# A change to a kernel

A Trainium2 kernel in raw Bass. Each change is traced through the code before it is run; then its result is given, and at the end why.

## The inputs

From the reference program:

~~~python
D_MODEL = 1024
BATCH = 1
SEQ = 256
DEPTH = 1
DEC_BATCH = 8
DEC_SEQ = 16
PAST_LEN = 512
CHUNK = 64
Q_BLOCK = 128
TOK_BLOCK = 128
EPS = 1e-6
H_A = 8
KVH_A = 2
GRP_A = H_A // KVH_A
DH_A = 64
H_IDX = 8
D_IDX = 64
TOPK_MAX = 256
H_B = 4
DK_B = 64
DV_B = 128
ROT_BASE = 10000.0
W_A = H_A * DH_A
W_B = H_B * DV_B
D_MIX = W_A + W_B
SPLIT_SIZES = (H_A * DH_A, KVH_A * DH_A, KVH_A * DH_A, H_IDX * D_IDX, D_IDX, H_IDX,
               H_B * DK_B, H_B * DK_B, H_B * DV_B, W_B)
D_IN = H_A * DH_A + 2 * KVH_A * DH_A + H_IDX * D_IDX + D_IDX + H_IDX + 2 * H_B * DK_B + H_B * DV_B + W_B
N_KEYS = 128
N_EXPERTS = N_KEYS * N_KEYS
PEER_HEADS = 8
PEER_TOPK = 16
D_PKEY = 256
D_PHALF = D_PKEY // 2
kernel_name = 'hybrid_dsa_retention_peer_stream_step'
_drawn_inputs = setup_inputs
def setup_inputs(seed: int = 0) -> dict:
    key = jax.random.key(seed)
    ks = jax.random.split(key, 16)
    def nrm(k, shape, s):
        return jax.random.normal(k, shape, jnp.float32) * s
    return {
        'x_prompt': nrm(ks[0], (BATCH, SEQ, D_MODEL), 1.0),
        'x_sample': nrm(ks[1], (DEC_BATCH, DEC_SEQ, D_MODEL), 1.0),
        'cache_attn_k': nrm(ks[2], (DEPTH, DEC_BATCH, PAST_LEN, KVH_A, DH_A), 1.0),
        'cache_attn_v': nrm(ks[3], (DEPTH, DEC_BATCH, PAST_LEN, KVH_A, DH_A), 1.0),
        'cache_idx_k': nrm(ks[4], (DEPTH, DEC_BATCH, PAST_LEN, D_IDX), 1.0),
        'state_retention': nrm(ks[5], (DEPTH, DEC_BATCH, H_B, DK_B, DV_B), 0.5),
        'ln1_g': 1.0 + nrm(ks[6], (DEPTH, D_MODEL), 0.02),
        'w_in': nrm(ks[7], (DEPTH, D_MODEL, D_IN), D_MODEL ** -0.5),
        'w_out': nrm(ks[8], (DEPTH, D_MIX, D_MODEL), D_MIX ** -0.5),
        'ln2_g': 1.0 + nrm(ks[9], (DEPTH, D_MODEL), 0.02),
        'peer_w_query': nrm(ks[10], (DEPTH, D_MODEL, PEER_HEADS * D_PKEY), D_MODEL ** -0.5),
        'peer_keys1': nrm(ks[11], (DEPTH, N_KEYS, D_PHALF), D_PHALF ** -0.5),
        'peer_keys2': nrm(ks[12], (DEPTH, N_KEYS, D_PHALF), D_PHALF ** -0.5),
        'peer_u': nrm(ks[13], (DEPTH, N_EXPERTS, D_MODEL), D_MODEL ** -0.5),
        'peer_v': nrm(ks[14], (DEPTH, N_EXPERTS, D_MODEL), PEER_HEADS ** -0.5),
        'ln_final_g': 1.0 + nrm(ks[15], (D_MODEL,), 0.02),
    }
def setup_inputs(seed=0):
    import zlib
    import numpy as np
    out = dict(_drawn_inputs(seed))
    spreads = {}
    factors = {}
    for name, (base, spread) in spreads.items():
        noise = np.random.default_rng([zlib.crc32(name.encode()), seed]).standard_normal(out[name].shape)
        drawn = base * np.exp(spread * noise) if base else spread * noise
        out[name] = jnp.asarray(drawn.astype(out[name].dtype))
    for name, factor in factors.items():
        out[name] = (out[name] * factor).astype(out[name].dtype)
    return out
~~~

## The kernel

This version passes the check below. Parts that the changes do not touch are left out, as marked.

~~~python
from contextlib import ExitStack
import numpy as np
import concourse.bass as bass
from concourse import mybir
F32 = mybir.dt.float32
BF16 = mybir.dt.bfloat16
U32 = mybir.dt.uint32
ALU = mybir.AluOpType
ACT = mybir.ActivationFunctionType
AX = mybir.AxisListType
P = 128
D = 1024
KC = D // P
TILES = 3
NTOK = TILES * P
STREAMS, STEPS, PAST = 8, 16, 512
HA, KVH, GRP, DH = 8, 2, 4, 64
HI = 8
HB, DK, DV = 4, 64, 128
# ... lines 20 to 23 left out
HP, KP, NK = 8, 16, 128
UNITS = TILES * HP
G = 8
RING = 2
EPS = 1e-6
# ... lines 29 to 32 left out
def constants():
# ... lines 34 to 51 left out
    half = (t // STEPS % 2)[None, :] == (t[:, None] // DK)
# ... lines 53 to 64 left out
def build(nc, a, o):
    with ExitStack() as ctx:
        def sb(name, shape, dt=F32):
            return ctx.enter_context(nc.sbuf_tensor(name, shape, dt))
        def sem(name):
            return ctx.enter_context(nc.semaphore(name))
# ... lines 71 to 85 left out
        sumsq, ms, rstd = sb("sumsq", [P, 9]), sb("ms", [P, 9]), sb("rstd", [P, 9])
# ... lines 87 to 91 left out
        below, gsum, rgsum, euler = sb("below", [P, KP]), sb("gsum", [P, 1]), sb("rgsum", [P, 1]), sb("euler", [P, 1])
# ... lines 93 to 97 left out
        ps = ctx.enter_context(nc.psum_tensor("ps", [P, 8, 512], F32))
        psf = ps[:, :, :].rearrange("p b n -> p (b n)")
# ... lines 100 to 102 left out
        def at(region, off, n):
            return region[:, off:off + n]
# ... lines 105 to 108 left out
        B = wtf[:, SLOT:3 * SLOT]
# ... lines 110 to 139 left out
        g2b = at(keep, 0, D)
# ... lines 141 to 145 left out
        relu1 = at(B, 5888, 1024).rearrange("p (b n) -> p b n", b=2)
# ... lines 147 to 180 left out
        qzb = at(B, 3712, D).rearrange("p (b k g t) -> p b k g t", b=STREAMS, k=KVH, g=GRP)
# ... lines 182 to 185 left out
        h2 = at(work, 0, D)
        h2r = [masks[:, :].rearrange("p (j n) -> p j n", j=2), at(B, 0, 2 * D).rearrange("p (j n) -> p j n", j=2)]
        h2T = at(work, 1024, D).rearrange("p (c t) -> p c t", c=KC)
# ... lines 189 to 192 left out
        hot = at(work, 2688, 512).rearrange("p (e k r) -> p e k r", e=2, k=KP)
        diag = at(work, 3200, G * 64).rearrange("p (s n) -> p s n", s=G)
        spread = at(work, 3712, 2 * 2 * KP).rearrange("p (j e k) -> p j e k", j=2, e=2)
        flat = at(work, 3776, 2 * KP).rearrange("p (e k) -> p e k", e=2)
# ... lines 197 to 199 left out
        best = at(work, 4032, KP)
        besti = at(work, 4048, KP).bitcast(U32)
        rank = at(work, 4064, 32).bitcast(U32).rearrange("p (e k) -> p e k", e=2)
        rankf = at(work, 4096, 32).rearrange("p (e k) -> p e k", e=2)
# ... lines 204 to 209 stand in the diff
            if k == 0:
                return slot(at(rowf, SLOT, SLOT))
            return slot(wt[:, 0 if k < 7 else k - 4, :])
# ... lines 213 to 216 left out
        w_in = {n: sem("w_" + n) for n in ("kv", "qi", "qa", "vb", "qkb", "gb", "out0", "out1", "out2", "out3")}
        q_in = [sem(f"q_in{i}") for i in range(4)]
        x_in = [sem(f"x_in{t}") for t in range(TILES)]
        x_again = [sem(f"x_again{t}") for t in range(TILES)]
        g1_in, ident_in, small_in, keys_in = (sem(n) for n in ("g1_in", "ident_in", "small_in", "keys_in"))
        cs_again, dm_again, s0_in, ret_in, gf_in = (sem(n) for n in ("cs_again", "dm_again", "s0_in", "ret_in", "gf_in"))
        cki_in = [sem(f"cki_in{i}") for i in range(4)]
        ckv_in = [sem(f"ckv_in{i}") for i in range(4)]
        dup_ps, h2r_set, h2r_in = sem("dup_ps"), sem("h2r_set"), sem("h2r_in")
# ... lines 226 to 231 stand in the diff
        vb_ps, vb_sb, qk_ps, rotated, gb_ps, gb_sb = (sem(n) for n in ("vb_ps", "vb_sb", "qk_ps", "rotated", "gb_ps", "gb_sb"))
        kt_ps, kt_sb, w_ps, wz_zero, wz_set = (sem(n) for n in ("kt_ps", "kt_sb", "w_ps", "wz_zero", "wz_set"))
        dots, relued, summed, scored, biased = (sem(n) for n in ("dots", "relued", "summed", "scored", "biased"))
        sc_ps, smax, expd, pscaled, pt_ps, pt_sb, pv_ps, pv_sb = (sem(n) for n in (
            "sc_ps", "smax", "expd", "pscaled", "pt_ps", "pt_sb", "pv_ps", "pv_sb"))
        rt_ps, rt_sb, s_ps, s_masked, kdec = (sem(n) for n in ("rt_ps", "rt_sb", "s_ps", "s_masked", "kdec"))
        o_ps, o_norm, o_var, o_rstd, sp_ps, sp_sb, ss_ps, ss_sb = (sem(n) for n in (
            "o_ps", "o_norm", "o_var", "o_rstd", "sp_ps", "sp_sb", "ss_ps", "ss_sb"))
        q_twice, qz_zero, qz_set, qz_used, kz_set = (sem(n) for n in ("q_twice", "qz_zero", "qz_set", "qz_used", "kz_set"))
        qzb_zero, qzb_set, sel_set = sem("qzb_zero"), sem("qzb_set"), sem("sel_set")
        mt_ps, mt_sb, wout = sem("mt_ps"), sem("mt_sb"), sem("wout")
        h2t_ps, h2t_act, h2t_dve = sem("h2t_ps"), sem("h2t_act"), sem("h2t_dve")
        q_ps, q_sb, sc2_ps, topped, best_set, gexp, chosen, spread_ps, picked = (sem(n) for n in (
            "q_ps", "q_sb", "sc2_ps", "topped", "best_set", "gexp", "chosen", "spread_ps", "picked"))
        dotted, gelued, weighed, diagd, acc, y_init, y_read, y_out = (sem(n) for n in (
            "dotted", "gelued", "weighed", "diagd", "acc", "y_init", "y_read", "y_out"))
        landed = [sem(f"landed{s}") for s in range(G)]
        chain = sem("dve_chain")
# ... lines 250 to 252 left out
        H2_STAT, Y_STAT = (3, 4, 6), (5, 7, 8)
        ATT2 = 154
        Y_BANK = (6, 6, 0)
        Q_LOADS = (0, 1, 2, 3, 2, 1, 0, 1, 2, 3)
# ... lines 257 to 263 stand in the diff
            return q_at(u) + (3 if u == 2 else 5 if u in HURRIED else 11)
        def scores_at(u):
            return {2: 10, 3: 24, 4: 34, 16: 232, 17: 248}.get(u, 16 * u - 34)
# ... lines 267 to 273 stand in the diff
        def spread_psum(u):
            return ps[:, 5 if u else 4, 256:320]
        def own(u):
            return slice(u % RING * KP, (u % RING + 1) * KP)
        class Clock:
            now = -1
            def until(self, n):
                while self.now < n:
                    yield
# ... lines 283 to 288 left out
        def _(sp):
            sp.dma_start(x[:, 0, :], a["x"][0]).then_inc(x_in[0], 16)
            sp.dma_start(g1b, a["ln1_g"].partition_broadcast(P)).then_inc(g1_in, 16)
# ... lines 292 to 303 left out
            sp.dma_start(g2b, a["ln2_g"].partition_broadcast(P)).then_inc(keys_in, 16)
            for e in range(2):
                sp.dma_start(at(rowf, (2 + e) * SLOT, SLOT), a[f"w_out{e}"]).then_inc(w_in[f"out{e}"], 16)
            def load_q(k):
                if k == 1:
                    sp.wait_ge(qa_ps, 3)
                elif 0 < k < 7:
                    sp.wait_ge(q_ps, [u for u in range(UNITS) if q_load(u) < k][-1] + 1)
                dst = wt[:, 0 if k < 7 else k - 4, :] if k else at(rowf, SLOT, SLOT)
                sp.dma_start(dst, a[f"w_q{Q_LOADS[k]}"]).then_inc(q_in[max(0, k - 6)], 16)
            load_q(0)
            sp.wait_ge(kv_sb, TILES)
            for t in range(TILES):
                for k, (c0, c1) in enumerate(((0, P), (P, 2 * P), (2 * P, 2 * P + DH))):
                    sp.dma_start(o["kv"][t][k], kvnat[t][:, c0:c1]).then_inc(kv_out, 16)
            sp.wait_ge(hready, TILES + 1)
            for q in range(2):
                for j in range(2):
                    sp.dma_start(h2r[0][64 * q:64 * q + 64, j, :], h2[64 * j:64 * j + 64, :]).then_inc(h2r_in, 16)
            load_q(1)
# ... lines 324 to 327 left out
            load_q(2)
# ... lines 329 to 331 left out
            load_q(3)
# ... lines 333 to 345 left out
            load_q(4)
# ... lines 347 to 353 left out
            load_q(5)
            sp.wait_ge(mt_ps, TILES)
            load_ckv(2)
            load_ckv(3)
            for b in range(4, STREAMS):
                sp.wait_ge(pv_ps, ATT[2] + b - 3)
                load_ckv(b)
                if b == 4:
                    load_q(6)
            sp.wait_ge(pv_ps, ATT[2] + STREAMS)
# ... lines 364 to 379 stand in the diff
            sp.wait_ge(y_done, 16 * 4)
        @block.gpsimd
        def _(pool):
            def take_rstd(n):
                pool.wait_ge(msd, n + 1)
                pool.tensor_tensor(rstd[:, n:n + 1], ms[:, n:n + 1], half4[:, 0:1], ALU.pow).then_inc(rsd, 1)
# ... lines 386 to 391 left out
            for n in range(TILES):
                take_rstd(n)
            pool.wait_ge(kv_ps, TILES)
# ... lines 395 to 398 left out
            take_rstd(H2_STAT[0])
            def gate_exp(u):
                pool.wait_ge(best_set, u + 1)
                pool.tensor_tensor(ebest[:, u % 2, :], euler[:, 0:1].broadcast_to([P, KP]), below[:], ALU.pow).then_inc(gexp, 1)
            gate_exp(0)
            gates_after = {gate_after(u): u for u in range(1, UNITS)}
            def gather(n):
                s = n % G
                if n % KP == 0:
                    pool.wait_ge(picked, n // KP + 1)
# ... lines 409 to 412 left out
                if n >= G:
                    pool.wait_ge(acc, (n - G) // 2 + 1)
                pool.indirect_dma_start(row[s], None, a["uv"], bass.IndirectOffsetOnAxis(
                    ap=ids[:, own(n // KP).start + n % KP:own(n // KP).start + n % KP + 1], axis=0)).then_inc(landed[s], 16)
            for n in range(UNITS * KP):
# ... lines 418 to 425 left out
                if n == 81:
                    take_rstd(H2_STAT[1])
# ... lines 428 to 432 left out
                if n == 140:
                    take_rstd(Y_STAT[0])
                if n == 142:
                    pool.wait_ge(ss_ps, 1)
# ... lines 437 to 442 stand in the diff
        @block.tensor
        def _(pe):
            def mm(out, lhsT, rhs, start=True, stop=True):
                return nc.tensor.matmul(out, lhsT, rhs, start=start, stop=stop)
# ... lines 447 to 450 left out
            def norm_t(t):
                pe.wait_ge(hready, t + 1)
# ... lines 453 to 470 left out
            def index_queries(t, bank, j0, j1):
                for j in range(j0, j1):
                    for c in range(KC):
                        last = mm(ps[:, bank, j * P:(j + 1) * P], w_qi[:, c, j * P:(j + 1) * P], hT(t, c), c == 0, c == KC - 1)
                if j1 == 4:
                    last.then_inc(qi_ps, 1)
# ... lines 477 to 497 left out
            pe.wait_ge(kv_sb, TILES)
# ... lines 499 to 513 left out
            for b in range(2):
                pe.wait_ge(relued, b + 1)
# ... lines 516 to 542 left out
            for j in range(8):
                last = tr(psf[:, j * P:(j + 1) * P], prob0[:, j, :])
# ... lines 545 to 579 left out
                for c in range(4, KC):
                    out_part(0, e, c)
            def later_qa(j):
# ... lines 583 to 589 stand in the diff
                last.then_inc(dots, 1)
            def sums_1(b):
                pe.wait_ge(relued, DOTS[1] + b + 1)
                for g in range(2):
                    i = 2 * b + g
                    last = mm(ps[:, 3, 0:256], wz[:, i * P:(i + 1) * P], relu1[:, b % 2, g * 256:(g + 1) * 256], i == 0, i == 7)
                last.then_inc(summed, 1)
            def twice(t, i, bank):
                j, e = divmod(i, 2)
                r = slice(64 * j, 64 * j + 64)
                mm(ps[:, bank, :], pair[r, :], h2[r, e * 512:(e + 1) * 512]).then_inc(dup_ps, 1)
            SCORES1 = ((1, 2), (0, 3))
            def scores_1(c):
# ... lines 603 to 608 left out
                for g in range(2):
                    for k in range(KVH):
                        r = slice(64 * k, 64 * k + 64)
# ... lines 612 to 618 stand in the diff
                if t == 2:
                    pe.wait_ge(pv_sb, ATT[2] + STREAMS)
                for c in range(KC):
                    last = tr(ps[:, 3 * (c // 4), (c % 4) * P:(c % 4 + 1) * P], h2[:, c * P:(c + 1) * P])
                last.then_inc(h2t_ps, 1)
            def query_part(u, part):
                t, h = divmod(u, HP)
# ... lines 626 to 639 left out
                for c in (c0, c0 + 1):
                    last = mm(q_psum[:, e * P:(e + 1) * P], w_q(q_load(u))[:, c, col:col + P], h2T[:, c, :], c == 0, c == KC - 1)
                if part == 7:
                    last.then_inc(q_ps, 1)
            def query(u):
                for part in range(8):
                    query_part(u, part)
            def query_scores(u):
                if u == 0:
                    pe.wait_ge(keys_in, 32)
                if u >= 1:
                    pe.wait_ge(topped, u)
                if u >= 2:
                    pe.wait_ge(picked, u if u - 1 in AHEAD else u - 1)
                pe.wait_ge(q_sb, u + 1)
                for e in range(2):
                    last = mm(sc_psum[:, e * P:(e + 1) * P], qT[:, u % 2, e, :], keysT[:, e, :])
                last.then_inc(sc2_ps, 1)
            def spread_out(u):
                pe.wait_ge(chosen, u + 1)
                if u == 0:
                    pe.wait_ge(q_sb, 1)
                elif u not in AHEAD:
                    pe.wait_ge(topped, min(u + 2, UNITS))
                mm(spread_psum(u), pair[:], spread.rearrange("p j e k -> p (j e k)")).then_inc(spread_ps, 1)
            def y_start(t):
                if t == 1:
                    pe.wait_ge(y_read, 1)
                if t == 2:
                    pe.wait_ge(h2r_set, 8)
                pe.wait_ge(x1_done, 2 * t + 2)
                for e in range(2):
                    last = mm(ps[:, Y_BANK[t] + e, :], ident[:], x[:, t, e * 512:(e + 1) * 512], True, False)
                last.then_inc(y_init, 1)
# ... lines 674 to 703 stand in the diff
            pe.wait_ge(qi_sb, 3)
            y_start(0)
            add_experts(0)
# ... lines 707 to 714 left out
            def next_queries():
                for u in range(2, UNITS):
                    yield from until(q_at(u))
                    for part in range(8):
                        query_part(u, part)
                        if part == 7 or part == 3 and u > 3 or part % 2 and u not in HURRIED:
                            yield
            def next_scores():
                for u in range(2, UNITS):
                    yield from until(scores_at(u))
                    query_scores(u)
            def next_spreads():
                for u in range(1, UNITS):
                    yield from until(spread_at(u))
                    spread_out(u)
            PROJECTIONS = ((14, "qkb", 1, 3), (24, "vb", 1, 3), (30, "vb", 2, 2),
                           (36, "gb", 1, 3), (42, "qkb", 2, 2), (48, "gb", 2, 3))
            def projections():
                for start, name, t, bank in PROJECTIONS:
# ... lines 734 to 745 left out
                    if start == 48:
                        pe.wait_ge(gb_sb, 2)
# ... lines 748 to 812 left out
            def retention_2():
                pe.wait_ge(q_twice, 2)
                pe.wait_ge(scored, 3)
                pe.wait_ge(h2r_set, 4)
# ... lines 817 to 859 left out
            def own_sums_2():
                pe.wait_ge(cached, 1)
                for b in range(2):
                    pe.wait_ge(relued, OWN + b + 1)
# ... lines 864 to 866 left out
            def dots_2(b):
                if b == 0:
                    pe.wait_ge(mt_sb, 2)
                    pe.wait_ge(gb_sb, 3)
                if b >= 2:
                    pe.wait_ge(relued, CACHE + b - 1)
# ... lines 873 to 875 left out
            def sums_2(b):
                if b == 0:
                    pe.wait_ge(wz_set, 3)
                pe.wait_ge(relued, CACHE + b + 1)
# ... lines 880 to 919 left out
            def twice_1():
                for i in range(4):
                    yield from until(84 + 4 * i)
                    pe.wait_ge(x1_done, 4)
                    if i > 0:
                        pe.wait_ge(h2r_set, i)
# ... lines 926 to 949 left out
            def later_background():
# ... lines 951 to 977 left out
                twice(2, 0, 0)
                twice(2, 1, 1)
# ... lines 980 to 985 stand in the diff
                    y_start(n // (HP * KP))
                if n > 4:
                    add_experts(n, n % (HP * KP) == HP * KP - 2)
                clock.tick(n, *gens)
        @block.scalar
        def _(act):
            def A(*args, **kw):
                return nc.scalar.activation(*args, **kw)
            def copy(out, in_):
                return A(out, in_, ACT.Copy)
            def bank4(bank):
                return ps[:, bank, :].rearrange("p (c t) -> p c t", c=4)
            def first_square(t):
                act.wait_ge(x_in[t], 16)
                A(hnat[:, t % 2, :], x[:, t, :], ACT.Square, accum_out=sumsq[:, t:t + 1]).then_inc(sqd, 1)
            def first_take(t):
                act.wait_ge(ht_ps, t + 1)
                dst = hT12[:, 0:4, (t - 1) * P:t * P] if t else hT0[:, 0:4, :]
                copy(dst, bank4(2 * (t % 2))).then_inc(ht_act, 1)
# ... lines 1005 to 1010 left out
            for t in range(TILES):
                act.wait_ge(kv_ps, t + 1)
                copy(kvnat[t], ps[:, 6 + t % 2, 0:NKV]).then_inc(kv_sb, 1)
            def index_queries(t, dst, bank):
                act.wait_ge(qi_ps, t + 1)
                for e in range(2):
                    ins = copy(dst[:, :, e::2, :].rearrange("p g j t -> p j g t"),
                               ps[64 * e:64 * e + 64, bank, :].rearrange("p (j g t) -> p j g t", j=4, g=8))
                return ins
            index_queries(0, qiT0[0:64, :, :, :], 4).then_inc(qi_sb, 1)
            for b in range(2):
                act.wait_ge(dots, b + 1)
                A(relu0[:, b * 512:(b + 1) * 512], ps[:, b, :], ACT.Relu).then_inc(relued, 1)
            act.wait_ge(qa_ps, 1)
            copy(qaT0, ps[:, 7, :].rearrange("p (g t) -> p g t", g=GRP)).then_inc(qa_sb, 1)
            act.wait_ge(rt_ps, 1)
            copy(qT0, ps[:, 2, 0:256].rearrange("p (s t) -> p s t", s=2))
            copy(kT0, ps[:, 2, 256:512].rearrange("p (s t) -> p s t", s=2)).then_inc(rt_sb, 1)
            act.wait_ge(smax, 1)
            for j in range(8):
                ins = A(prob0[:, j, :], ps[:, j // 4, j % 4 * P:(j % 4 + 1) * P], ACT.Exp,
                        bias=negmax[:, j:j + 1], scale=DH ** -0.5, accum_out=esum[:, j:j + 1])
            ins.then_inc(expd, 1)
            act.wait_ge(vb_ps, 1)
            copy(vb0, ps[:, 6, :]).then_inc(vb_sb, 1)
            act.wait_ge(pt_ps, 1)
            copy(probT0, psf[:, 0:8 * P]).then_inc(pt_sb, 1)
            act.wait_ge(pv_ps, 1)
            copy(mixT0[:, 0:4, :], bank4(5)).then_inc(pv_sb, 1)
            act.wait_ge(gb_ps, 1)
            A(gs0, ps[:, 7, :], ACT.Silu).then_inc(gb_sb, 1)
            act.wait_ge(mt_ps, 1)
            copy(mixT0[:, 4:8, :], bank4(3)).then_inc(mt_sb, 1)
            def square(n, src, scratch):
                A(scratch, src, ACT.Square, accum_out=sumsq[:, n:n + 1]).then_inc(sqd, 1)
            def h2_take(t):
                act.wait_ge(h2t_ps, t + 1)
                if t > 0:
                    act.wait_ge(q_ps, t * HP)
                copy(h2T[:, 0:4, :], bank4(0)).then_inc(h2t_act, 1)
            def take_q(u):
                act.wait_ge(q_ps, u + 1)
                if u >= 2:
                    act.wait_ge(sc2_ps, u - 1)
                copy(qT[:, u % 2, :, :], q_psum.rearrange("p (e t) -> p e t", e=2)).then_inc(q_sb, 1)
            def later_qi():
                index_queries(2, qiT2[64:128, :, :, :], 7)
                for e in range(2):
                    ins = copy(qiT2[0:64, 0::2, e::2, :].rearrange("p g j t -> p j g t"),
                               ps[64 * e:64 * e + 64, 7, :].rearrange("p (j g t) -> p j g t", j=4, g=8)[:, :, 0::2, :])
                ins.then_inc(qi_sb, 1)
            def relu_1(b):
# ... lines 1063 to 1069 stand in the diff
            def later_qa(b):
                act.wait_ge(qa_ps, b + 2)
                for t in range(2):
                    ins = copy(qaT[t + 1][:, 2 * b:2 * b + 2, :],
                               ps[:, 3 * b, :].rearrange("p (j t s) -> p t j s", j=2, t=2)[:, t, :, :])
                ins.then_inc(qa_sb, 1)
            def exps_1(c):
                act.wait_ge(smax, ATT[1] + c + 1)
                banks = ((1, 2), (0, 3))[c]
                for j in range(4):
                    ins = A(prob1[:, c, j, :], ps[:, banks[j // 2], j % 2 * 256:(j % 2 + 1) * 256], ACT.Exp,
# ... lines 1081 to 1090 stand in the diff
            relu_1(3)
            later_qi()
            take_q(1)
            clock = Clock()
            until = clock.until
            def weigh(n):
                s = n % G
                act.wait_ge(dotted, n + 1)
                A(zact[:, s:s + 1], zdot[:, s:s + 1], ACT.Gelu).then_inc(gelued, 1)
                act.wait_ge(gelued, n + 1)
                g = own(n // KP).start + n % KP
                A(wgt[:, s:s + 1], zact[:, s:s + 1], ACT.Copy, scale=gates[:, g:g + 1]).then_inc(weighed, 1)
                act.wait_ge(weighed, n + 1)
                A(diag[:, s, :], pair[:, 0:64], ACT.Copy, scale=wgt[:, s:s + 1]).then_inc(diagd, 1)
            def next_queries():
                for u in range(2, UNITS):
                    yield from until(take_at(u))
                    take_q(u)
            def natural():
                for start, dst, t, bank, s, done, func in ((33, vb, 1, 3, vb_ps, vb_sb, ACT.Copy), (39, vb, 2, 2, vb_ps, vb_sb, ACT.Copy),
                                                           (45, gs, 1, 3, gb_ps, gb_sb, ACT.Silu), (57, gs, 2, 3, gb_ps, gb_sb, ACT.Silu)):
                    yield from until(start)
                    act.wait_ge(s, t + 1)
                    A(dst[t], ps[:, bank, :], func).then_inc(done, 1)
            def prob_t1(c):
                for half, bank in enumerate((1, 2) if c == 0 else (0, 2)):
                    act.wait_ge(pt_ps, PT[1] + 2 * c + half + 1)
                    copy(probT1[:, half, :, :], bank4(bank)).then_inc(pt_sb, 1)
            def values_1(c):
                act.wait_ge(pv_ps, ATT[1] + c + 1)
                copy(mixT[:, 2 * c:2 * c + 2, :], ps[:, 1 + c, 0:256].rearrange("p (g t) -> p g t", g=2)).then_inc(pv_sb, 1)
            def mix_take(t):
                act.wait_ge(mt_ps, t + 1)
                copy(mixT[:, 4:8, :], bank4(0)).then_inc(mt_sb, 1)
            def own_relu_2(b):
                act.wait_ge(dots, OWN + b + 1)
                act.wait_ge(summed, CACHE + STREAMS)
                A(relu2[:, b, :], ps[:, 3 * b, :], ACT.Relu).then_inc(relued, 1)
            def relu_2(b):
# ... lines 1130 to 1132 left out
                A(relu2[:, b % 2, :], ps[:, 3 * (b % 2), :], ACT.Relu).then_inc(relued, 1)
            def exp_2(b):
# ... lines 1135 to 1137 left out
                A(prob2[:, b % 2, :], psf[:, 0:640], ACT.Exp, bias=negmax[:, 0:1], scale=DH ** -0.5,
                  accum_out=esum[:, 0:1]).then_inc(expd, 1)
            def prob_t2(b):
# ... lines 1141 to 1143 left out
                copy(probT2, psf[:, 1024:1024 + 640]).then_inc(pt_sb, 1)
# ... lines 1145 to 1151 left out
            def background():
# ... lines 1153 to 1164 left out
                copy(rT1, bank4(0)).then_inc(rt_sb, 1)
# ... lines 1166 to 1183 left out
                copy(score2[:, 0:512], ps[:, 2, :]).then_inc(cached, 1)
# ... lines 1185 to 1195 left out
                for b in range(2):
                    copy(rotq2[:, :, b, :, :], rot[2][:, 0:HB, :, :]).then_inc(q_twice, 1)
                yield from until(105)
                act.wait_ge(rt_ps, 3)
                copy(qTd, bank4(0)).then_inc(rt_sb, 1)
                act.wait_ge(rt_ps, 4)
                copy(kTs, ps[:, 1, 0:256].rearrange("p (s t) -> p s t", s=2)).then_inc(rt_sb, 1)
# ... lines 1203 to 1205 left out
                for q in range(4):
                    for e in range(2):
                        for h in range(HB):
                            col = (2 + 2 * q + e) * HB + h
                            ins = A(kz[q][:, h, e, :], rot[2][:, HB + h, :, :].rearrange("p e d -> p (e d)"), ACT.Copy,
                                    scale=kd[:, col:col + 1])
# ... lines 1212 to 1216 left out
                for h in range(HB):
                    A(s0[:, :, h, :], ps[:, 0:4, h * P:(h + 1) * P], ACT.Copy, scale=float(np.exp(STEPS * LG[h]))).then_inc(ss_sb, 1)
# ... lines 1219 to 1224 left out
                for k in range(KVH):
                    r = slice(64 * k, 64 * k + 64)
                    copy(qzb[r, :, k, :, :], qaT[2][r, :, :].rearrange("p g (b t) -> p b g t", b=STREAMS)).then_inc(qzb_set, 1)
                    yield
                copy(selb, ident_bf[:].rearrange("p (b a t) -> p b a t", b=STREAMS, a=1).broadcast_to(
# ... lines 1230 to 1242 left out
                square(H2_STAT[2], x[:, 2, :], h2)
                yield from until(ATT2 + 69)
                h2_take(2)
# ... lines 1246 to 1251 stand in the diff
            def y_square(t):
                act.wait_ge(y_read, t + 1)
                square(Y_STAT[t], x[:, t, :], h2r[t % 2][:, 0, :])
# ... lines 1255 to 1261 left out
            for n in range(UNITS * KP):
                t = n // (HP * KP)
                if n > 5:
                    weigh(n)
                if n == t * HP * KP + 1 and t > 0:
                    y_take(t - 1)
# ... lines 1268 to 1275 stand in the diff
            count = {}
            def then(ins, s=chain):
                key = s.name
                count[key] = count.get(key, 0) + 1
                ins.then_inc(s, 1)
                dve.wait_ge(s, count[key])
            def bank4(bank):
                return ps[:, bank, :].rearrange("p (c t) -> p c t", c=4)
            def mean_square(n):
                dve.wait_ge(sqd, n + 1)
                then(V.tensor_scalar(ms[:, n:n + 1], sumsq[:, n:n + 1], 1.0 / D, EPS, ALU.mult, ALU.add), msd)
            def normed(out, n, t, gain, s):
                dve.wait_ge(rsd, n + 1)
                then(V.scalar_tensor_tensor(out, x[:, t, :], rstd[:, n:n + 1], gain, ALU.mult, ALU.mult), s)
            def set_weights(dst, c0=0, bank=2):
                then(V.tensor_tensor(
                    dst.rearrange("p (g s) -> p g s", s=144)[:, :, 0:STEPS],
                    ps[:, bank, c0:c0 + P].rearrange("p (g s) -> p g s", g=8),
                    m16[:].rearrange("p (a s) -> p a s", a=1).broadcast_to([P, 8, STEPS]), ALU.mult), wz_set)
# ... lines 1295 to 1302 left out
            def set_bias(bias, score):
                then(V.tensor_scalar(bias, score, -3.36e38, OFF, ALU.is_gt, ALU.mult), biased)
            def row_max(step, src, c, w):
# ... lines 1306 to 1312 left out
                then(V.tensor_scalar(negmax[:, c:c + w], rowmax[:, c:c + w], -(DH ** -0.5), None, ALU.mult), smax)
            def scale_probs(step, prob, c, w):
# ... lines 1315 to 1317 left out
                then(V.tensor_tensor(prob, prob, resum[:, c:c + w].rearrange("p (j a) -> p j a", a=1).broadcast_to(shape), ALU.mult), pscaled)
# ... lines 1319 to 1346 left out
            def o_normed(t, bank):
# ... lines 1348 to 1352 left out
                dve.wait_ge(gb_sb, t + 1)
                then(V.tensor_tensor(mixnat[t], mixnat[t], gs[t], ALU.mult), o_norm)
            def add_mix(t, e):
                dve.wait_ge(wout, 2 * t + e + 1)
                if t > 0:
                    dve.wait_ge(x_again[t], 16)
                half = x[:, t, e * 512:(e + 1) * 512]
                then(V.tensor_tensor(half, ps[:, (4 + e, 1, 1 + e)[t], :], half, ALU.add), x1_done)
            def h2_take(t):
                dve.wait_ge(h2t_ps, t + 1)
                if t > 0:
                    dve.wait_ge(q_ps, t * HP)
                then(V.tensor_copy(h2T[:, 4:8, :], bank4(3)), h2t_dve)
# ... lines 1366 to 1388 left out
            def top16_pairs(u):
                then(V.tensor_copy(topf, topi))
                c4 = cand.rearrange("p (i j) -> p i j", i=KP)
                then(V.tensor_tensor(c4, top[:, 0, :].rearrange("p (i a) -> p i a", a=1).broadcast_to([P, KP, KP]),
                                     top[:, 1:2, :].broadcast_to([P, KP, KP]), ALU.add))
                yield
                if u >= 1:
                    dve.wait_ge(gexp, u)
                then(V.max(out=best[:, 0:8], in_=cand))
# ... lines 1398 to 1404 stand in the diff
                yield
            def top16_ids(u):
                V.tensor_scalar(rank[:, 0, :], besti, 4, None, ALU.logical_shift_right)
# ... lines 1408 to 1410 left out
                for e in range(2):
                    ins = (V.tensor_tensor(hot[:, e, :, :], rankf[:, e, :].rearrange("p (k a) -> p k a", a=1).broadcast_to([P, KP, KP]),
                                         iota[:].rearrange("p (a r) -> p a r", a=1).broadcast_to([P, KP, KP]), ALU.is_equal))
                then(ins)
                yield
                then(V.tensor_tensor(hot, hot, topf.rearrange("p e (a r) -> p e a r", a=1).broadcast_to([P, 2, KP, KP]), ALU.mult))
                yield
                then(V.tensor_reduce(half_id, hot, AX.X, ALU.add))
                yield
                dve.wait_ge(gexp, u + 1)
                then(V.tensor_reduce(gsum[:], ebest[:, u % 2, :], AX.X, ALU.add))
                then(V.reciprocal(rgsum[:], gsum[:]))
                V.tensor_scalar(flat[:, 1, :], ebest[:, u % 2, :], rgsum[:], None, ALU.mult)
                then(V.scalar_tensor_tensor(flat[:, 0, :], half_id[:, 0, :], float(NK), half_id[:, 1, :], ALU.mult, ALU.add))
                yield
                for j in range(2):
                    ins = V.tensor_scalar(spread[:, j, :, :], flat, side[:, j:j + 1], None, ALU.mult)
                then(ins, chosen)
            def spread_take(u):
                dve.wait_ge(spread_ps, u + 1)
                for q in range(2):
                    r = slice(64 * q, 64 * q + 64)
# ... lines 1433 to 1443 left out
            def first_norm(t):
                mean_square(t)
                if t == 0:
                    dve.wait_ge(g1_in, 16)
                normed(hnat[:, t % 2, :], t, t, g1b, hready)
# ... lines 1449 to 1473 left out
            then(V.tensor_tensor(score0, ps[:, 3, 0:P], bar[:, 0:P], ALU.add), scored)
# ... lines 1475 to 1482 left out
            for e in range(2):
                ins = V.tensor_tensor(am0[:, e::2, :], ps[:, 3 + e, 0:2 * P].rearrange("p (h i) -> p h i", h=2),
                                      dmask_a[:, e::2, 0:P], ALU.mult)
            then(ins, s_masked)
            decayed(kdn0, 0)
# ... lines 1488 to 1502 stand in the diff
            then(V.tensor_copy(score1[:, 0:P], ps[:, 3, 0:P]))
            then(V.tensor_tensor(score1[:, P:2 * P], ps[:, 3, P:2 * P], bar[:, 0:P], ALU.add), scored)
# ... lines 1505 to 1510 left out
            def next_top16():
                yield from until(3)
                for i, _ in enumerate(top16(1)):
                    if i % 4 == 3:
                        yield
# ... lines 1516 to 1526 stand in the diff
                row_max(1, [ps[:, b, :].rearrange("p (j n) -> p j n", j=2) for b in (1, 2)], 0, 4)
                yield from until(10)
# ... lines 1529 to 1533 left out
            def retention_1():
# ... lines 1535 to 1540 left out
                for e in range(2):
                    ins = V.tensor_tensor(am1[:, e::2, :], ps[:, e, :].rearrange("p (h i) -> p h i", h=2),
                                          dmask_b[:, e::2, :], ALU.mult)
# ... lines 1544 to 1559 left out
                add_mix(1, 0)
                yield from until(72)
                add_mix(1, 1)
                yield from until(75)
                mean_square(H2_STAT[1])
                yield from until(78)
                normed(h2, H2_STAT[1], 1, g2b, hready)
                yield from until(82)
                h2_take(1)
# ... lines 1569 to 1595 left out
            def index_2():
                yield from until(92)
                dve.wait_ge(summed, OWN + 2)
                then(V.tensor_tensor(own2, ps[:, 2, 0:P], bar[:, P:2 * P], ALU.add), scored)
# ... lines 1600 to 1609 left out
                then(V.tensor_scalar(own2[:, 0:STEPS], score2[:, 512:528], -3.36e38, OFF, ALU.is_gt, ALU.mult))
                then(V.tensor_tensor(bias2[:, 512:640].rearrange("p (b t) -> p b t", b=STREAMS),
                                     own2[:, 0:STEPS].rearrange("p (b t) -> p b t", b=1).broadcast_to([P, STREAMS, STEPS]),
                                     bar[:, P:2 * P].rearrange("p (b t) -> p b t", b=STREAMS), ALU.add))
                set_bias(bias2[:, 0:512], score2[:, 0:512])
            def attend_2():
                for b in range(STREAMS):
                    yield from until(ATT2 + 4 + 6 * b)
                    row_max(ATT[2] + b, [psf[:, 0:640].rearrange("p (j n) -> p j n", j=1)], 0, 1)
# ... lines 1619 to 1621 left out
                add_mix(2, 0)
                yield from until(ATT2 + 60)
                add_mix(2, 1)
                yield from until(ATT2 + 63)
                mean_square(H2_STAT[2])
                yield from until(ATT2 + 65)
                normed(h2, H2_STAT[2], 2, g2b, hready)
                yield from until(ATT2 + 69)
                h2_take(2)
# ... lines 1631 to 1633 left out
                yield from until(101)
                yield from retention_2()
                yield from attend_2()
# ... lines 1637 to 1648 stand in the diff
                t, s = n // (HP * KP), n % G
                if n == 0:
                    dve.wait_ge(h2r_in, 16 * 4)
                elif n % (HP * KP) == 0:
                    dve.wait_ge(h2r_set, 4 * t)
                dve.wait_ge(landed[s], (n // G + 1) * 16)
# ... lines 1655 to 1666 stand in the diff
    from concourse.bass_utils import run_bass_kernel_spmd
    def chunked(w):
        return w.reshape(KC, P, -1).transpose(1, 0, 2).reshape(P, -1)
# ... lines 1670 to 1676 left out
    rows_out = np.concatenate([qcols, np.arange(HA * DH, D)])
    arrays = {
        "x": np.concatenate([np.asarray(x_prompt).reshape(2, P, D), np.asarray(x_sample).reshape(1, P, D)]),
        "ln1_g": np.asarray(ln1_g)[0], "ln2_g": np.asarray(ln2_g)[0], "ln_final_g": np.asarray(ln_final_g),
# ... lines 1681 to 1700 left out
    shapes = {"y": (TILES, P, D), "k": (TILES, P, P), "v": (TILES, P, P), "ki": (TILES, P, DH),
              "state_p": (P, 2, DV), "state_s": (2, DK, 4, HB, DV)}
    outs = {k: nc.dram_tensor(f"out_{k}", s, F32, kind="ExternalOutput").ap() for k, s in shapes.items()}
    outs["kv"] = [[outs["k"][t], outs["v"][t], outs["ki"][t]] for t in range(TILES)]
# ... lines 1705 to 1714 left out
~~~

## The check

Each version is built for the chip and then run in the instruction-level simulator with its race detector on. The run must end, and the outputs must be finite and agree with the reference within bounds. A version can fail by a data race, a semaphore race, a deadlock, NaN or inf, wrong values, a read of memory that it has not written, or a refusal by the build. The simulator fills memory that was never written with NaN and refuses most reads of bytes that still belong to an earlier tile.

## Change 1, to the kernel above

~~~diff
--- before.py
+++ after.py
@@ -204,6 +204,7 @@
         half_id = at(work, 3840, 32).rearrange("p (e k) -> p e k", e=2)
         ebest = at(work, 3808, 2 * KP).rearrange("p (b k) -> p b k", b=2)
         gfb = g2b
+        ones = at(B, 3712, P)[0:1, :]
         def slot(region):
             return region.rearrange("p (c n) -> p c n", c=KC)
         def w_q(k):
@@ -226,6 +227,9 @@
         blank, warmed, half_set = sem("blank"), sem("warmed"), sem("half_set")
         kv_out, sp_out, ss_out, y_done = sem("kv_out"), sem("sp_out"), sem("ss_out"), sem("y_done")
         sqd, msd, rsd, hready, x1_done = (sem(n) for n in ("squares", "mean_square", "rstd", "h_ready", "x1_done"))
+        gained = sem("x_gained")
+        y_half, y_last = sem("y_half"), sem("y_last")
+        ones_set, gf_ps, gf_set = sem("ones_set"), sem("gf_ps"), sem("gf_set")
         cached = sem("cache_scores")
         ht_ps, ht_act, ht_dve = sem("ht_ps"), sem("ht_act"), sem("ht_dve")
         kv_ps, kv_sb, qi_ps, qi_sb, qa_ps, qa_sb = (sem(n) for n in ("kv_ps", "kv_sb", "qi_ps", "qi_sb", "qa_ps", "qa_sb"))
@@ -257,7 +261,7 @@
         def q_load(u):
             t, h = divmod(u, HP)
             return (0, 3, 6)[t] + h // 2
-        AHEAD, HURRIED, FAST = (1, 2, 15, 16), (2, 3, 8, 16), (2, 3, 16)
+        AHEAD, HURRIED, FAST = (1, 2, 15, 16), (2, 3, 8, 16), (2, 3, 16, 17, 18)
         def q_at(u):
             return {2: 8, 3: 10, 4: 20, 8: 88, 16: 224, 17: 230}.get(u, 16 * u - 48)
         def take_at(u):
@@ -267,7 +271,7 @@
         def top16_at(u):
             return scores_at(u) + 3
         def gate_after(u):
-            return top16_at(u) + (9 if u in FAST else 10 if u == 17 else 13) if u > 1 else 9
+            return top16_at(u) + (9 if u in FAST else 13) if u > 1 else 11
         def spread_at(u):
             return {1: 6, 2: 22, 15: 228, 16: 244}.get(u, 16 * u - 10)
         q_psum, sc_psum = ps[:, 4, 0:256], ps[:, 5, 0:256]
@@ -364,16 +368,19 @@
             sp.dma_start(x[:, 2, :], a["x"][2]).then_inc(x_again[2], 16)
             load_q(7)
             sp.wait_ge(hready, 2 * TILES)
-            sp.dma_start(gfb, a["ln_final_g"].partition_broadcast(P)).then_inc(gf_in, 16)
+            sp.dma_start(gfb[0:1, :], a["ln_final_g"].partition_broadcast(1)).then_inc(gf_in, 16)
             sp.wait_ge(wout, 2 * TILES)
             load_q(8)
+            load_q(9)
             sp.wait_ge(y_out, 1)
             sp.dma_start(o["y"][0], x[:, 0, :]).then_inc(y_done, 16)
-            load_q(9)
             sp.wait_ge(y_out, 2)
             sp.dma_start(o["y"][1], x[:, 1, :]).then_inc(y_done, 16)
             for e in range(2):
-                sp.wait_ge(y_out, 3 + e)
+                if e == 0:
+                    sp.wait_ge(y_out, 3)
+                else:
+                    sp.wait_ge(y_last, 1)
                 sp.dma_start(o["y"][2][:, e * 512:(e + 1) * 512], x[:, 2, e * 512:(e + 1) * 512]).then_inc(y_done, 16)
             sp.wait_ge(sp_out, 16)
             sp.wait_ge(ss_out, 16)
@@ -437,6 +444,7 @@
                     pool.memset(qzb, 0.0).then_inc(qzb_zero, 1)
                 if n == 223:
                     take_rstd(H2_STAT[2])
+                    pool.memset(ones, 1.0).then_inc(ones_set, 1)
                 if n == 268:
                     take_rstd(Y_STAT[1])
             take_rstd(Y_STAT[2])
@@ -583,7 +591,7 @@
                 last = flipped(ps[:, 3 * (j // 2), j % 2 * 256:(j % 2 + 1) * 256], w_qa, j, hT12)
                 if j % 2:
                     last.then_inc(qa_ps, 1)
-            DOTS1 = (1, 2, 7, 0)
+            DOTS1 = (1, 2, 0, 1)
             def dots_1(b):
                 for g in range(2):
                     last = mm(ps[:, DOTS1[b], g * 256:(g + 1) * 256], qiT1[0:DH, 2 * b + g, :, :], kiw[0:DH, :])
@@ -612,7 +620,11 @@
                         last = mm(ps[:, SCORES1[c][k], g * 256:(g + 1) * 256], qaT[1][r, 2 * c + g, :], kaT01[r, :], False, g == 1)
                 last.then_inc(sc_ps, 1)
             def h2_t(t):
-                pe.wait_ge(hready, TILES + t + 1)
+                if t == 0:
+                    pe.wait_ge(gained, 2)
+                    pe.wait_ge(sqd, H2_STAT[0] + 1)
+                else:
+                    pe.wait_ge(hready, TILES + t + 1)
                 if t == 1:
                     pe.wait_ge(gb_sb, 3)
                     pe.wait_ge(mt_sb, 2)
@@ -674,30 +686,34 @@
             def add_experts(n, stop=False):
                 pe.wait_ge(diagd, n + 2)
                 for e in range(2):
+                    if e == 1 and n == UNITS * KP - 2:
+                        last.then_inc(y_half, 1)
                     for j in range(2):
                         s = (n + j) % G
                         last = mm(ps[64 * j:64 * j + 64, Y_BANK[n // (HP * KP)] + e, :], diag[:, s, :], row[s][:, D + e * 512:D + (e + 1) * 512], False, stop)
                 last.then_inc(acc, 1)
             mm(ps[:, 2, 0:P], e8[64:64 + HI, :], kiw[64:64 + HI, P:2 * P]).then_inc(w_ps, 1)
-            index_queries(1, 6, 0, 3)
+            index_queries(1, 6, 0, 1)
             h2_t(0)
+            index_queries(1, 6, 1, 2)
+            query(0)
+            index_queries(1, 6, 2, 3)
+            query_scores(0)
             index_queries(1, 6, 3, 4)
-            query(0)
+            pe.wait_ge(gb_sb, 1)
+            index_queries(2, 7, 0, 1)
             pe.wait_ge(qi_sb, 2)
             pe.wait_ge(wz_set, 2)
             dots_1(0)
             dots_1(1)
-            query_scores(0)
-            pe.wait_ge(gb_sb, 1)
             dots_1(2)
+            sums_1(0)
             dots_1(3)
-            sums_1(0)
             sums_1(1)
+            spread_out(0)
             sums_1(2)
             sums_1(3)
-            index_queries(2, 7, 0, 2)
-            spread_out(0)
-            index_queries(2, 7, 2, 4)
+            index_queries(2, 7, 1, 4)
             query(1)
             later_qa(0)
             query_scores(1)
@@ -980,6 +996,13 @@
                 yield
                 twice(2, 2, 2)
                 twice(2, 3, 3)
+                yield from until(242)
+                pe.wait_ge(h2r_set, 12)
+                pe.wait_ge(ones_set, 1)
+                pe.wait_ge(gf_in, 16)
+                for e in range(2):
+                    last = mm(ps[:, 2 + e, :], ones, gfb[0:1, e * 512:(e + 1) * 512])
+                last.then_inc(gf_ps, 1)
             gens = (next_spreads(), next_scores(), next_queries(), background(), later_background(), index_2(), twice_1(), projections())
             for n in range(0, UNITS * KP, 2):
                 if n > 0 and n % (HP * KP) == 0:
@@ -1063,7 +1086,7 @@
                 act.wait_ge(dots, DOTS[1] + b + 1)
                 if b >= 2:
                     act.wait_ge(summed, DOTS[1] + b - 1)
-                A(relu1[:, b % 2, :], ps[:, (1, 2, 7, 0)[b], :], ACT.Relu).then_inc(relued, 1)
+                A(relu1[:, b % 2, :], ps[:, (1, 2, 0, 1)[b], :], ACT.Relu).then_inc(relued, 1)
             def twice(t, i, bank):
                 act.wait_ge(dup_ps, 4 * t + i - 3)
                 copy(h2r[t % 2][:, i // 2, i % 2 * 512:(i % 2 + 1) * 512], ps[:, bank, :]).then_inc(h2r_set, 1)
@@ -1081,10 +1104,10 @@
                             bias=negmax[:, 4 * c + j:4 * c + j + 1], scale=DH ** -0.5, accum_out=esum[:, 4 * c + j:4 * c + j + 1])
                 ins.then_inc(expd, 1)
             act.wait_ge(x1_done, 2)
-            square(H2_STAT[0], x[:, 0, :], h2)
+            square(H2_STAT[0], x[:, 0, :], h2T.rearrange("p c t -> p (c t)"))
             h2_take(0)
+            take_q(0)
             index_queries(1, qiT1[0:64, :, :, :], 6).then_inc(qi_sb, 1)
-            take_q(0)
             relu_1(0)
             relu_1(1)
             relu_1(2)
@@ -1246,6 +1269,9 @@
                 for i in range(4):
                     yield from until(ATT2 + 78 + i)
                     twice(2, i, i)
+                yield from until(247)
+                act.wait_ge(gf_ps, 1)
+                copy(gfb, psf[:, 1024:2048]).then_inc(gf_set, 1)
             def y_take(t):
                 act.wait_ge(acc, (t + 1) * HP * KP // 2)
                 copy(x[:, t, :], psf[:, 6 * 512:8 * 512]).then_inc(y_read, 1)
@@ -1268,8 +1294,14 @@
                 clock.tick(n, *gens)
                 if n == t * HP * KP + 3 and t > 0:
                     y_square(t - 1)
+            act.wait_ge(y_half, 1)
+            A(h2r[0][:, 1, 0:512], ps[:, 0, :], ACT.Square, scale=D ** -0.5, accum_out=sumsq[:, 0:1])
             act.wait_ge(acc, UNITS * KP // 2)
-            square(Y_STAT[2], psf[:, 0:D], h2r[0][:, 0, :])
+            A(h2r[0][:, 1, 512:D], ps[:, 1, :], ACT.Square, scale=D ** -0.5,
+              accum_out=sumsq[:, Y_STAT[2]:Y_STAT[2] + 1]).then_inc(sqd, 1)
+            act.wait_ge(rsd, Y_STAT[2] + 1)
+            act.wait_ge(gained, 4)
+            A(x[:, 2, 512:D], x[:, 2, 512:D], ACT.Copy, scale=rstd[:, Y_STAT[2]:Y_STAT[2] + 1]).then_inc(y_last, 1)
         @block.vector
         def _(dve):
             V = nc.vector
@@ -1398,7 +1430,11 @@
                 then(V.match_replace(out=cand2, in_to_replace=best[:, 0:8], in_values=cand, imm_value=TAKEN))
                 yield
                 then(V.max(out=best[:, 8:16], in_=cand2))
-                then(V.tensor_scalar(below[:], best, best[:, 0:1], None, ALU.subtract), best_set)
+                if u < HP:
+                    then(V.tensor_scalar(below[:], best, best[:, 0:1], rstd[:, H2_STAT[0]:H2_STAT[0] + 1],
+                                         ALU.subtract, ALU.mult), best_set)
+                else:
+                    then(V.tensor_scalar(below[:], best, best[:, 0:1], None, ALU.subtract), best_set)
                 yield
                 V.max_index(besti[:, 0:8], best[:, 0:8], cand)
                 then(V.max_index(besti[:, 8:16], best[:, 8:16], cand2))
@@ -1488,15 +1524,18 @@
             dve.wait_ge(o_ps, 1)
             o_stats(0, 2)
             o_normed(0, 2)
-            add_mix(0, 0)
-            add_mix(0, 1)
             dve.wait_ge(keys_in, 32)
+            for e in range(2):
+                add_mix(0, e)
+                half = slice(e * 512, (e + 1) * 512)
+                then(V.tensor_tensor(h2[:, half], x[:, 0, half], g2b[:, half], ALU.mult), gained)
+            h2_take(0)
             mean_square(H2_STAT[0])
-            normed(h2, H2_STAT[0], 0, g2b, hready)
+            dve.wait_ge(rsd, H2_STAT[0] + 1)
+            then(V.tensor_scalar(h2, h2, rstd[:, H2_STAT[0]:H2_STAT[0] + 1], None, ALU.mult), hready)
             dve.wait_ge(w_ps, 2)
             dve.wait_ge(wz_zero, 2)
             set_weights(wz)
-            h2_take(0)
             whole(top16(0))
             spread_take(0)
             dve.wait_ge(summed, CACHE)
@@ -1516,11 +1555,11 @@
                 for u in range(2, UNITS):
                     yield from until(top16_at(u))
                     for i, _ in enumerate(top16(u)):
-                        if u not in FAST + (17,) or u in FAST and i % 2 or u == 17 and i % 3:
+                        if u not in FAST or i % 2:
                             yield
             def next_spreads():
                 for u in range(1, UNITS):
-                    yield from until(spread_at(u) + (4 if u in (1, 17) else 3))
+                    yield from until(spread_at(u) + (3 if u > 1 else 4))
                     spread_take(u)
             def attention_1():
                 yield from until(8)
@@ -1637,12 +1676,12 @@
             def finals():
                 yield from until(134)
                 mean_square(Y_STAT[0])
-                yield from until(230)
-                dve.wait_ge(gf_in, 16)
-                normed(x[:, 0, :], Y_STAT[0], 0, gfb, y_out)
                 yield from until(262)
                 mean_square(Y_STAT[1])
-                yield from until(272)
+                yield from until(276)
+                dve.wait_ge(gf_set, 1)
+                normed(x[:, 0, :], Y_STAT[0], 0, gfb, y_out)
+                yield from until(282)
                 normed(x[:, 1, :], Y_STAT[1], 1, gfb, y_out)
             gens = (next_spreads(), next_top16(), background(), index_2(), finals())
             for n in range(UNITS * KP):
@@ -1655,12 +1694,17 @@
                 V.tensor_tensor_reduce(row[s][:, 0:D], row[s][:, 0:D], h2r[t % 2][:, n % 2, :], 1.0, 0.0, ALU.mult, ALU.add,
                                        zdot[:, s:s + 1]).then_inc(dotted, 1)
                 clock.tick(n, *gens)
-            mean_square(Y_STAT[2])
+            for e in range(2):
+                if e == 0:
+                    dve.wait_ge(y_half, 1)
+                else:
+                    dve.wait_ge(acc, UNITS * KP // 2)
+                then(V.tensor_tensor(x[:, 2, e * 512:(e + 1) * 512], ps[:, e, :], gfb[:, e * 512:(e + 1) * 512], ALU.mult), gained)
+            dve.wait_ge(sqd, Y_STAT[2] + 1)
+            then(V.tensor_scalar(ms[:, Y_STAT[2]:Y_STAT[2] + 1], sumsq[:, 0:1], sumsq[:, Y_STAT[2]:Y_STAT[2] + 1], EPS,
+                                 ALU.add, ALU.add), msd)
             dve.wait_ge(rsd, Y_STAT[2] + 1)
-            dve.wait_ge(acc, UNITS * KP // 2)
-            for e in range(2):
-                then(V.scalar_tensor_tensor(x[:, 2, e * 512:(e + 1) * 512], ps[:, e, :], rstd[:, Y_STAT[2]:Y_STAT[2] + 1],
-                                            gfb[:, e * 512:(e + 1) * 512], ALU.mult, ALU.mult), y_out)
+            then(V.tensor_scalar(x[:, 2, 0:512], x[:, 2, 0:512], rstd[:, Y_STAT[2]:Y_STAT[2] + 1], None, ALU.mult), y_out)
 def kernel(x_prompt, x_sample, cache_attn_k, cache_attn_v, cache_idx_k, state_retention, ln1_g, w_in, w_out, ln2_g,
            peer_w_query, peer_keys1, peer_keys2, peer_u, peer_v, ln_final_g):
     import concourse.bacc as bacc
~~~

### Trace

1. Hunks in order.
 - `ones`: first partition of B at 3712..3840, an alias of `qzb`.
 - New semaphores `gained`, `y_half`, `y_last`, `ones_set`, `gf_ps`, `gf_set`.
 - `FAST` gains 17 and 18; `gate_after` changes.
 - SP: `ln_final_g` goes to one partition of `gfb`; `load_q(9)` moves up; the last half of y waits `y_last`.
 - Pool: memset of `ones` at n == 223.
 - PE: `DOTS1` becomes (1, 2, 0, 1); `h2_t(0)` waits `gained` and `sqd`; `y_half` is added in `add_experts`; the prologue is reordered; a broadcast matmul goes into banks 2 and 3 at 242.
 - ACT: `relu_1` banks, the scratch of the first h2 square, the order of `take_q(0)`, a copy of `gfb` at 247, a split last square and a last scale.
 - DVE: `below` scaled by rstd for u < 8, a split h2 for tile 0, spread timing, `finals`, and a split tail.

2. Does h2 of tile 0 get ordered correctly? DVE does `add_mix(0, e)` and writes `h2[:, half]` with `gained`, reaching 2. ACT waits `x1_done` 2 and squares x into the `h2T` bytes, reaching `sqd` 4. PE waits `gained` 2 and `sqd` 4 before transposing to banks 0 and 3. Both `h2_take(0)` copies wait `h2t_ps` 1, so they follow the scratch write. DVE then waits `rsd` 4 and scales h2 in place. It had already waited on `h2t_ps`, so PE's reads of h2 are finished. `hready` still becomes 4 once, and SP's duplicate DMAs wait `TILES + 1` = 4. The earlier occupants of `work` stand in left-out lines. On the printed lines the order holds.

3. Is the routing for tile 0 still right without the norm? The queries for u = 0..7 come from `x*g2`, so scores differ by the positive factor rstd per token. Ranking is unchanged, and `below` becomes (best − best0)·rstd through two F32 `[P, 1]` scalars. The Trainium skill asks two pointer scalars to share a dtype, which they do. Units from 8 on keep the normed h2 and the old branch. The values agree.

4. Prologue banks. `dots_1(2)` goes to bank 0, whose transpose ACT has copied before `take_q(0)` in its own order. PE waits `qi_sb` 2, which ACT signals after `take_q(0)`. `dots_1(3)` reuses bank 1 and follows `sums_1(0)`, which waits `relued, DOTS[1] + 1`, so `relu_1(0)` has read bank 1. `relu_1` uses the same tuple as PE. `index_queries(2, 7, 0, 1)` follows `gb_sb` 1, and `qi_ps` still rises only where `j1 == 4`. ACT's order `h2_take(0)`, `take_q(0)`, `index_queries(1)` matches PE's `h2_t(0)`, `query(0)`, index 3..4, and `query_scores(0)` waits `q_sb` 1, already reachable. No cycle here.

5. `ones`: who else uses its bytes? `qzb` is read for the attention of tile 2. Pool writes after `take_rstd(H2_STAT[2])`, that is `msd` 7. DVE's statistic 6 follows `add_mix(2, 1)`, hence `wout` 6, which comes after that attention on PE. The memset then signals `ones_set`. Closed on the printed users.

6. `gfb`: SP loads it after `hready` 6, the last DVE read of `g2b`. PE waits `gf_in` 16, multiplies a [1, 128] by a [1, 512] twice, and ACT copies the banks back after `gf_ps`. A contraction of 1 gives a broadcast of the row. The operands are sound.

7. The new PE block has three waits: `pe.wait_ge(h2r_set, 12)`, `pe.wait_ge(ones_set, 1)`, `pe.wait_ge(gf_in, 16)`. Can `h2r_set` reach 12? The printed increment is in ACT's `twice`: `copy(h2r[t % 2]...).then_inc(h2r_set, 1)`. It waits `dup_ps, 4 * t + i - 3`, which is 1..4 for t = 1 and 5..8 for t = 2. For t = 0 it would be −3..0. PE raises `dup_ps` once per `twice` in `twice_1` (i = 0..3) and in the four calls `twice(2, 0, 0)` to `twice(2, 3, 3)`, eight in all. Tile 0's h2r is filled by DMA on `h2r_in`, not by this semaphore.

8. Could left-out lines add four more? The printed waits fix the count. PE's `twice_1` waits `h2r_set, i` for i = 1, 2, 3, so the count starts at 0 when tile 1 begins. `retention_2` waits 4 after tile 1. DVE waits `4 * t`: 4 at n = 128 and 8 at n = 256. `y_start(2)` waits 8 for the banks that `twice(2, ...)` fills. So four increments per tile for tiles 1 and 2 give 8. For 12, ACT would need a third round, and there is no third tile after t = 2. The ACT text after the `twice(2, i, i)` loop is printed: `yield from until(247)`, then `act.wait_ge(gf_ps, 1)`, with no increment. So 12 is not met.

9. What follows from the wait? PE's generators run inside `clock.tick(n, *gens)`, and their instructions enter PE's stream in that order. At n = 242 PE stops with `h2r_set` at 8. No later `add_experts`, so `acc` stops. Pool's `gather(n)` waits `acc, (n - G) // 2 + 1` and starves within a few slots. DVE waits `spread_ps` 17 and ACT waits `gf_ps`, both at about 247. All four engines stop, and SP stays at its waits on later PE work or y. Nothing external can raise the semaphore.

10. The tail. `add_experts(382)` signals `y_half` on the last bank 0 matmul, and the e == 1 matmuls write bank 1. ACT squares `ps[:, 0, :]` and DVE multiplies `ps[:, 0, :]`, both released by `y_half` with no order between them; the same holds for bank 1 after `acc`. The Trainium skill counts a ScalarE read beside a VectorE read of one bank and quadrant as a collision. That is a second, possible fault, but it lies behind the stopped PE.

11. The rest of the tail. `sumsq[:, 0:1]` is written by ACT before the Square that raises `sqd` to 9, and the ACT queue is FIFO. The scale D^−0.5 makes each accumulator a share of the mean, and the two plus EPS give `ms`. `h2r[0][:, 1]` is free, since `weigh(383)` waited `dotted` 384. `gained` reaches 4 before ACT scales the second half. SP's `load_q(9)` waits `q_ps` 22, which does not depend on `y_out`. These close.

12. Ranking: the wait for 12 on a semaphore whose increments total 8 holds on every schedule and is met at pair 242, before the bank sharing at the end. The forecast is a hang.

Verdict before the run: it deadlocks (chance of passing: 5 in 100).

### Result

The version deadlocked.

~~~text
DeadlockException: Deadlock detected!
simulate(): machine quiescent with 21 timeline(s) still parked — deadlock:
  core 0 I-1258: parked on SemWait { wait: SyncWait { sync_type: semaphore, id: 232, ant_name: Some("acc"), wait_mode: sem_ge_imm, wait_value: Some(123), wait_reg: None }, receive_overhead_ns: 8 }
  core 0 I-158: parked on SemWait { wait: SyncWait { sync_type: semaphore, id: 235, ant_name: Some("y_out"), wait_mode: sem_ge_imm, wait_value: Some(1), wait_reg: None }, receive_overhead_ns: 0 }
  core 0 I-3811: parked on SemWait { wait: SyncWait { sync_type: semaphore, id: 138, ant_name: Some("h2r_set"), wait_mode: sem_ge_imm, wait_value: Some(12), wait_reg: None }, receive_overhead_ns: 12 }
  core 0 I-6163: parked on SemWait { wait: SyncWait { sync_type: semaphore, id: 156, ant_name: Some("gf_ps"), wait_mode: sem_ge_imm, wait_value: Some(1), wait_reg: None }, receive_overhead_ns: 8 }
[cut]
~~~

## Trying a fix

Steps 7 and 8 found it: the message's `h2r_set` wait for 12 is PE's at pair 242, while ACT's `twice` raises it only 8 times. Count 8 already proves banks 2 and 3 read. The parked `acc` 123, `gf_ps` 1 and `y_out` 1 follow; the list is cut.

~~~diff
--- before.py
+++ after.py
@@ -998,5 +998,5 @@
                 twice(2, 3, 3)
                 yield from until(242)
-                pe.wait_ge(h2r_set, 12)
+                pe.wait_ge(h2r_set, 8)
                 pe.wait_ge(ones_set, 1)
                 pe.wait_ge(gf_in, 16)
~~~

ACT's last two tile 2 copies read banks 2 and 3 and bring the count to 8 by about slot 235, so PE can pass at 242 and still may not overwrite unread banks. ACT's `gf_ps` wait and DVE's `gf_set` wait then follow in turn. The main risk is what the stop hid: the unordered ACT and DVE reads of banks 0 and 1 in the tail, and aliases of `ones` or wt slot 5 in left-out lines. Chance of passing: 86 in 100.

The patched version failed with a data race.

~~~text
PsumBankConflict: PSUM bank conflict (core 0): Activation READ(ps) and the earlier DVE READ(ps) both use PSUM bank 0, partitions 0-31, and nothing orders them: the earlier instruction is DVE instruction #1862 and engine Activation is only synchronized with DVE instructions through #1861. Two engines may not access one 2048-byte PSUM bank within the same 32-partition quadrant at the same time, reads included and whether or not their bytes overlap (here partitions 0-127 on DVE and 0-127 on Activation): the bank is one single-ported RAM per partition and the hardware does not arbitrate. On trn2 the NEFF runs to completion and NRT reports TRAINIUM_NC_ERROR_TYPE_PSUM_COLLISION (NRT_EXEC_COMPLETED_WITH_ERR, code 1004), a colliding read can return corrupted data and a colliding Activation or DVE write is mostly dropped; measured for every pairing of a PE write, an Activation read or write and a DVE read or write in one block, clean across quadrants and across banks. Order the two with a semaphore wait, or put them on different banks. (neuron-cc's scheduler fences such pairs, in a pass conco
~~~

### A second try, on top of the first

The first fault is gone: the `h2r_set` wait no longer stops PE, and step 10's bank sharing now shows. DVE #1862 is likely the tail's `tensor_tensor` on `ps[:, 0, :]`. The change releases it and ACT's first tail Square by the same `y_half` 1; ACT knows DVE only through #1861, likely the last product, which `weigh(383)` awaits as `dotted` 384. Bank 1 has the same slip after `acc`. A repair must order the two readers on each bank. DVE raises `gained` to 3 after its bank 0 read and to 4 after bank 1, on top of tile 0's 2, without waiting on ACT in between. So ACT can wait 3 and 4 before its squares, with no new semaphore; the later wait for 4 moves up. The message is cut after that.

~~~diff
--- before.py
+++ after.py
@@ -1296,10 +1296,11 @@
                     y_square(t - 1)
             act.wait_ge(y_half, 1)
+            act.wait_ge(gained, 3)
             A(h2r[0][:, 1, 0:512], ps[:, 0, :], ACT.Square, scale=D ** -0.5, accum_out=sumsq[:, 0:1])
             act.wait_ge(acc, UNITS * KP // 2)
+            act.wait_ge(gained, 4)
             A(h2r[0][:, 1, 512:D], ps[:, 1, :], ACT.Square, scale=D ** -0.5,
               accum_out=sumsq[:, Y_STAT[2]:Y_STAT[2] + 1]).then_inc(sqd, 1)
             act.wait_ge(rsd, Y_STAT[2] + 1)
-            act.wait_ge(gained, 4)
             A(x[:, 2, 512:D], x[:, 2, 512:D], ACT.Copy, scale=rstd[:, Y_STAT[2]:Y_STAT[2] + 1]).then_inc(y_last, 1)
         @block.vector
~~~

Each bank is now read by DVE first and by ACT after `gained`, so neither pair overlaps. DVE waits for `sqd` 9 only after raising `gained` to 4, so no cycle arises, and the final scale still follows both waits. PE's last matmuls touch bank 1 while bank 0 is read, which is allowed. What remains is a fault later in the tail or wrong values, since the stop came before the outputs were compared. Chance of passing: 86 in 100.

The patched version passed the check.

The run confirms both repairs together: PE gets past pair 242, and the tail reads of banks 0 and 1 are ordered. It was not run on a chip. The second patch cures the bank sharing by giving up the overlap of ACT's squares with DVE's products on one bank; ACT on bank 0 may still run beside DVE on bank 1. The new `gained` waits for banks 0 and 1 were not tested one by one. What #1861 and #1862 are was read as likely.

## Why change 1 failed

Two rules decide the case. From the code: a wait's value may not exceed the increments that can reach it. The earlier waits on `h2r_set` asked for at most 8, the full count. No schedule can meet such a wait, so a chip would hang too (not run).

From the Trainium skill's page on PSUM: ScalarE and VectorE may not access one bank and quadrant at the same time, two reads included. Before the change, DVE read the banks only after `rsd` 9, which Pool raises after `msd` 9, which followed `sqd` 9 from ACT's one Square over both banks. The chain through ACT's Square ordered the readers. The change took the products in front of DVE's `sqd` wait and released both engines by the same PE semaphores. A chip could raise a collision and give a read wrong data (not run).

The trace in hindsight. The forecast was right. Step 7 decided it by counting eight `dup_ps` and eight `h2r_set` increments, and step 8 tied the total to the waits for 4 and 8. Step 9's chain matches the parked `acc`, `gf_ps` and `y_out`.

Step 10's second fault was real: the first try's run stopped on it as soon as PE could get past the wait. Step 12 was right to rank it behind the hang.

Step 11 leaned on "the ACT queue is FIFO" for the first accumulator, which is issue order. In the patched version DVE's read of `sumsq[:, 0:1]` still rests on the `sqd` increment of the Square behind it, and the check accepts this.

Steps 2 and 5 rest on left-out users of `work` and `qzb`. Step 11 is false in one clause: `load_q` waits on `q_ps` only under `elif 0 < k < 7`, so `load_q(9)` has no wait on `q_ps` 22, and SP is parked past it at `y_out` 1. The verdict did not rest on that clause.

To carry over. When a change adds a wait on an existing semaphore, count every increment that can reach it, and check which tiles use that semaphore at all. Here tile 0 used another one, so three tiles gave 8 and not 12. When one increment releases two engines, or nothing else orders them, check whether both then access the same PSUM bank and quadrant, reads included.
